# A change to a kernel

A Trainium2 kernel in Tile. Each change is traced through the code before it is run; then its result is given, and at the end why.

## The inputs

From the reference program:

~~~python
D_MODEL = 1024
BATCH = 1
SEQ = 1024
DEPTH = 1
DEC_BATCH = 8
DEC_SEQ = 8
PAST_LEN = 8192
PAGE_SIZE = 128
SSD_EXPAND = 2
SSD_WIDTH = SSD_EXPAND * D_MODEL
SSD_HEAD_DIM = 64
SSD_HEADS = SSD_WIDTH // SSD_HEAD_DIM
SSD_GROUPS = 8
SSD_HEADS_PER_GROUP = SSD_HEADS // SSD_GROUPS
SSD_STATE = 128
SSD_CONV = 4
SSD_CHUNK = 128
SSD_CONV_DIM = SSD_WIDTH + 2 * SSD_GROUPS * SSD_STATE
S5_WIDTH = D_MODEL
S5_GROUP_SIZE = 16
S5_GROUPS = S5_WIDTH // S5_GROUP_SIZE
S5_STATE = 64
DT_MIN = 0.001
DT_MAX = 0.1
NORM_EPS = 1e-6
PROJ_SIZES = (SSD_WIDTH, SSD_CONV_DIM, SSD_HEADS, S5_WIDTH, S5_WIDTH, D_MODEL, D_MODEL)
PROJ_DIM = sum(PROJ_SIZES)
kernel_name = 'hybrid_ssd_s5_gated_decode_step'
_first_inputs = setup_inputs
_narrow_inputs = setup_inputs
~~~

The reference program's inputs, by name, type and shape:

~~~text
x_prompt: float32 [1, 1024, 1024]
x_sample: float32 [8, 8, 1024]
state_conv: float32 [1, 8, 3, 4096]
state_ssm: float32 [1, 8, 32, 64, 128]
state_s5_re: float32 [1, 8, 64, 64]
state_s5_im: float32 [1, 8, 64, 64]
norm_w: float32 [1, 1024]
w_in: float32 [1, 1024, 10272]
conv_w: float32 [1, 4, 4096]
conv_b: float32 [1, 4096]
dt_bias: float32 [1, 32]
A_log: float32 [1, 32]
D_ssd: float32 [1, 32]
ssd_norm_w: float32 [1, 2048]
w_down_ssd: float32 [1, 2048, 1024]
lam_re: float32 [1, 64, 64]
lam_im: float32 [1, 64, 64]
log_dt: float32 [1, 64]
B_re: float32 [1, 64, 64, 16]
B_im: float32 [1, 64, 64, 16]
C_re: float32 [1, 64, 16, 64]
C_im: float32 [1, 64, 16, 64]
D_s5: float32 [1, 1024]
w_glu: float32 [1, 1024, 1024]
b_glu: float32 [1, 1024]
w_down_s5: float32 [1, 1024, 1024]
w_out: float32 [1, 1024, 1024]
final_norm_w: float32 [1024]
~~~

## The kernel

This version passes the check below. Parts that the changes do not touch are left out, as marked.

~~~python
import math
from contextlib import ExitStack
from itertools import chain
import numpy as np
import concourse.bacc as bacc
import concourse.bass as bass
import concourse.tile as tile
from concourse import mybir
from concourse.bass_utils import run_bass_kernel_spmd
F32 = mybir.dt.float32
F32R = mybir.dt.float32r
I32 = mybir.dt.int32
AF = mybir.ActivationFunctionType
ALU = mybir.AluOpType
MUL, ADD, SUB, MAX, MIN = ALU.mult, ALU.add, ALU.subtract, ALU.max, ALU.min
P = 128
TOK = 1088
BLOCKS = ((0, 512), (512, 288), (800, 288))
HALF, QTR = 544, 272
RAW, SQ = 4, 5
EARLY = 5
RATE_S5, RATE_SSD = 1.55, 1.65
WARM = 8
EPS = 1e-6
NOSYNC = mybir.DependencyInfo(mybir.DependencyClass.NoSync, mybir.DependencyReason.DATA)
NEG = -1e30
STORES = {3: ((0, 2), (2, 4), (4, 6), (6, 8)), 5: ((0, 1), (5, 6), (1, 3), (6, 7), (3, 5), (7, 8))}
W_GLU, W_DS5, W_DSSD, W_OUT = 80, 88, 96, 112
C_ID, C_TRI, C_NEG, C_STRI, C_SNEG, C_SBLK, C_SB8, C_EYE, C_ONE, C_R4, C_S3 = 0, 128, 256, 384, 448, 512, 576, 584, 600, 728, 732
NCONST = 736
K_NW, K_CW, K_CB, K_SNW, K_BG, K_DS, K_D5, K_DTB, K_AL, K_FW = 0, 8, 136, 168, 184, 192, 208, 216, 248, 280
NPACK = 288
class Ordered:
    def __init__(self, tc, engine):
        self.tc, self.engine, self.last, self.filler = tc, engine, None, None
    def __getattr__(self, name):
        f = getattr(self.engine, name)
        def call(*args, **kw):
            ins = f(*args, **kw).ins
            if self.last is not None:
                self.tc.add_manual_dep(ins, self.last.name, NOSYNC, reason="order")
            self.last = ins
            if self.filler:
                filler, self.filler = self.filler, None
                next(filler, None)
                self.filler = filler
        return call
class Kernel:
    def __init__(self, ctx, tc, a):
        self.ctx, self.tc, self.a, self.nc = ctx, tc, a, tc.nc
        self.n = 0
        self.pe = Ordered(tc, tc.nc.tensor)
        self.sync0 = Ordered(tc, tc.nc.sync)
        self.side = []
        self.credit = 0.0
        self.sums = None
    def pool(self, name, side=None, **kw):
        p = self.tc.tile_pool(name=name, bufs=1, side=side, reuse_waits="tile", **kw)
        return p
    def name(self, s):
        self.n += 1
        return f"{s}_{self.n}"
    def t(self, pool, shape, tag, bufs=1, dt=F32):
        return pool.tile(shape, dt, tag=tag, bufs=bufs, name=self.name(tag))
    def mm(self, *args, **kw):
        self.pe.matmul(*args, **kw)
    def tr(self, *args):
        self.pe.transpose(*args)
    def psum(self, tag):
        bufs = {"d": 3, "t": 2, "y": 2, "s": 1}[tag]
        return self.pp.tile([P, 512], F32, tag=tag, bufs=bufs, name=self.name("ps" + tag))
    def rsqrt_steps(self, pool, v, shape, tag, V):
        y = self.t(pool, shape, tag + "y")
        w = self.t(pool, shape, tag + "w")
        V.tensor_scalar(y.bitcast(I32), v.bitcast(I32), 1, None, op0=ALU.logical_shift_right)
        yield y
        V.tensor_scalar(y.bitcast(I32), y.bitcast(I32), -1, 0x5F3759DF, op0=MUL, op1=ADD)
        yield y
        V.tensor_scalar(v, v, -0.5, None, op0=MUL)
        yield y
        for _ in range(3):
            V.tensor_tensor(w, v, y, op=MUL)
            yield y
            V.tensor_tensor(w, w, y, op=MUL)
            yield y
            V.scalar_tensor_tensor(y, w, 1.5, y, op0=ADD, op1=MUL)
            yield y
    def rsqrt(self, pool, v, shape, tag, V=None):
        for y in self.rsqrt_steps(pool, v, shape, tag, V or self.nc.vector):
            pass
        return y
    def weights(self, idx, sync=None, S=None, V=None, width=P):
        nc = self.nc
        raw = self.t(self.wp, [P, 8, width], "raw", 2)
        hi = self.t(self.wp, [P, 8, width], "whi", 2, F32R)
        lo = self.t(self.wp, [P, 8, width], "wlo", 2, F32R)
        (sync or nc.sync).dma_start(raw, self.a["wt"][idx] if idx is not None else self.a["wdt"])
        if S is None:
            self.split((hi, lo, raw), nc.scalar, nc.vector)
        return hi, lo, raw
    @staticmethod
    def split(w, S, V):
        hi, lo, raw = w
        S.copy(hi, raw)
        V.tensor_tensor(lo, raw, hi.bitcast(F32), op=SUB)
    def dense(self, idx, xh, xl, evac, width=P, blocks=BLOCKS, w=None, mid=None):
        wh, wl, _ = w or self.weights(idx, width=width)
        n = 8
        for bi, (b0, nb) in enumerate(blocks):
            ps = self.psum("d")
            for k in range(n):
                if mid and k == 4:
                    mid()
                for j, (l, m) in enumerate(((wh, xh), (wl, xh), (wh, xl))):
                    self.mm(ps[:width, :nb], l[:, k % 8], m[k][:, b0:b0 + nb],
                            start=k == 0 and j == 0, stop=k == n - 1 and j == 2)
            evac(bi, b0, nb, ps[:width, :nb])
            yield nb * len(blocks) / TOK if len(blocks) > 1 else 1
    def drive(self, main, rate=0.0):
        for part in main:
            self.credit += rate * (part or 1)
            while self.credit >= 1:
                self.credit -= 1
                self.stage()
    def stage(self):
        while self.side:
            try:
                next(self.side[0])
                return True
            except StopIteration:
                self.side.pop(0)
        return False
    def flush(self):
        while self.stage():
            pass
        self.credit = 0.0
    def cmul_steps(self, E, tmp, shape, ore, oim, ar, ai, br, bi, tag="cm"):
        for o, x, y, op in ((ore, br, bi, SUB), (oim, bi, br, ADD)):
            t1 = self.t(tmp, shape, tag + "1")
            t2 = self.t(tmp, shape, tag + "2")
            E.tensor_tensor(t1, ar, x, op=MUL)
            yield
            E.tensor_tensor(t2, ai, y, op=MUL)
            yield
            E.tensor_tensor(o, t1, t2, op=op)
            yield
    def cmul(self, *args, **kw):
        for _ in self.cmul_steps(*args, **kw):
            pass
    def setup(self):
# ... lines 151 to 155 left out
        self.dp = ctx.enter_context(self.tc.tile_pool(name="dram", bufs=1, space=bass.MemoryType.DRAM))
        self.cn = self.t(self.cp, [P, NCONST], "cn")
        self.pk = self.t(self.cp, [P, NPACK], "pk")
        cn = self.cn
        self.ident = cn[:, C_ID:C_ID + P]
        self.tri = cn[:, C_TRI:C_TRI + P]
        self.neg = cn[:, C_NEG:C_NEG + P]
        self.ones = cn[:, C_ONE:C_ONE + P]
        self.d = {}
        for nm, sh in (("cs", [32, TOK]), ("yz", [16, P, TOK]), ("ssq", [8, TOK]), ("rs", [8, TOK]),
                       ("sz5", [8, P, TOK]), ("ta", [8, P, TOK]), ("tb", [8, P, TOK]), ("mb", [8, P, TOK])):
            self.d[nm] = [self.dp.tile(sh[1:], F32, tag=f"{nm}{i}", name=f"d_{nm}{i}") for i in range(sh[0])] \
                if len(sh) == 3 else self.dp.tile(sh, F32, tag=nm, name=f"d_{nm}")
    def zt(self):
        return self.t(self.sg, [P, 512], "zt", 3)
    def norm_in(self, tiles, dst, V, params):
        nc, a, pk = self.nc, self.a, self.pk
        S, G = Ordered(self.tc, nc.scalar), Ordered(self.tc, nc.gpsimd)
        sync = self.sync0
        self.hh = [self.t(self.hp, [P, TOK], f"hh{k}", dt=F32R) for k in range(8)]
        self.hl = [self.t(self.hp, [P, TOK], f"hl{k}", dt=F32R) for k in range(8)]
        ws, bank, raw = {}, {}, {}
        W = HALF // 4
        nw = lambda k: pk[:, K_NW + k:K_NW + k + 1]
        sl = lambda h: slice(HALF * h, HALF * h + HALF)
        part = lambda h, b: slice(HALF * h + QTR * b, HALF * h + QTR * b + QTR)
        def weight(j, cuts=(0, 8)):
            ws[j] = [self.t(self.wp, [P, 8, P], tag, 2, dt) for tag, dt in (("whi", F32R), ("wlo", F32R), ("raw", F32))]
            for k in zip(cuts, cuts[1:]):
                sync.dma_start(ws[j][2][:, slice(*k)], a["wt"][tiles[j]][:, slice(*k)])
                yield
        def weight_split(j, k0, k1):
            wh, wl, wr = (x[:, k0:k1] for x in ws[j])
            S.copy(wh, wr)
            V.tensor_tensor(wl, wr, wh.bitcast(F32), op=SUB)
        def product(j, h, k):
            wh, wl, _ = ws[j]
            for b in range(2):
                if k == 0:
                    bank[j, h, b] = self.psum("tdyddtyd"[4 * h + 2 * (j % 2) + b])
                for i, (l, m) in enumerate(((wh, self.hh), (wl, self.hh), (wh, self.hl))):
                    self.mm(bank[j, h, b][:, :QTR], l[:, k], m[k][:, part(h, b)], start=k + i == 0, stop=k == 7 and i == 2)
        def pair(j, h, lag):
            for k in range(8 + lag):
# ... lines 200 to 203 left out
                for jj, kk in ((j, k), (j + 1, k - lag)):
                    if kk == 7:
                        for b in range(2):
                            ps = bank[jj, h, b][:, :QTR]
                            if jj < RAW:
                                raw[jj, h, b] = self.t(p0, [P, QTR], "z", 8)
                                S.copy(raw[jj, h, b], ps)
                            else:
                                self.silu_evac(dst[jj], HALF * h + QTR * b, ps)
                yield
        def some(g, n):
            for _ in range(n):
                next(g, None)
        with ExitStack() as st:
# ... lines 218 to 223 left out
            for _ in range(WARM):
                self.mm(acc[0][:, :P], wu, wu, start=True, stop=True)
            xr, sq, half = {}, {}, {}
            rsb = self.t(p0, [P, TOK], "rsb")
            def load(h, k):
                xr[h, k] = self.t(p0, [P, HALF], "x", 16)
                sync.dma_start(xr[h, k], a["xt"][:, k, sl(h)])
            def split_hi(k, h):
                S.activation(self.hh[k][:, sl(h)], xr[h, k], AF.Copy, scale=nw(k))
            def split_lo(k, h):
                V.scalar_tensor_tensor(self.hl[k][:, sl(h)], xr[h, k], nw(k), self.hh[k][:, sl(h)].bitcast(F32), op0=MUL, op1=SUB)
            def square(k, h, E):
                t = sq[h, k] = self.t(p0, [P, HALF], "sq", SQ)
                if E is S:
                    S.activation(t, xr[h, k], AF.Square)
                else:
                    E.tensor_tensor(t, xr[h, k], xr[h, k], op=MUL)
            def add(k, h):
                if k == 0 and h:
                    acc[h] = self.psum("s")
                for j in range(4):
                    self.mm(acc[h][32 * j:32 * j + 32, :W], on, sq[h, k][:, W * j:W * j + W], start=k == 0, stop=k == 7)
            def norms(h):
                v = self.t(p0, [P, W], "v")
                V.tensor_scalar(v, acc[h][:, :W], 1.0 / 1024, EPS, op0=MUL, op1=ADD)
                rs = self.rsqrt(p0, v, [P, W], "r", V)
                half[h] = self.t(p0, [P, 4, W], "sq", SQ)
                V.tensor_tensor(half[h], rs.unsqueeze(1).to_broadcast([P, 4, W]),
                                self.cn[:, C_R4:C_R4 + 4].unsqueeze(2).to_broadcast([P, 4, W]), op=MUL)
            def spread(h, b):
                ps = self.psum("s")
                self.mm(ps[:, :QTR], self.ones, half[h][:, 2 * b:2 * b + 2].rearrange("p j w -> p (j w)"), start=True, stop=True)
                S.copy(rsb[:, part(h, b)], ps[:, :QTR])
            def gates(h, js):
                todo = []
                for j in js:
                    for b in range(2):
                        z, th = raw[j, h, b], self.zt()[:, :QTR]
                        G.tensor_tensor(z, z, rsb[:, part(h, b)], op=MUL)
                        S.activation(th, z, AF.Tanh, scale=0.5)
                        todo.append((z, th, dst[j][:, part(h, b)]))
                        if len(todo) > 1:
                            gate(*todo.pop(0))
                        yield
                gate(*todo.pop())
            def gate(z, th, out):
                V.scalar_tensor_tensor(z, th, 1.0, z, op0=ADD, op1=MUL)
                sync.dma_start(out, z)
            def finish(h):
                def scale(k):
                    (G if h and k % 2 else V).tensor_tensor(xr[h, k], xr[h, k], rsb[:, sl(h)], op=MUL)
                scale(0)
                scale(1)
                for k in range(8):
                    if k < 6:
                        scale(k + 2)
                    split_hi(k, h)
                    split_lo(k, h)
                    yield
            w0 = weight(0, (0, 2, 8))
            sync.dma_start(pk[:, :8], a["pk"][:, :8])
            next(w0)
            load(0, 0)
# ... lines 287 to 289 left out
            for k in range(2, 8):
                load(0, k)
            sync.dma_start(self.cn, a["cn"])
            sync.dma_start(pk[:, 8:], a["pk"][:, 8:])
            for k in range(8):
                load(1, k)
# ... lines 296 to 305 left out
            for k in range(8):
                square(k, 0, S if k in (3, 5, 7) else G)
            for k in range(8):
                split_hi(k, 1)
# ... lines 310 to 312 left out
            A = pair(0, 0, 2)
# ... lines 314 to 323 left out
            A = pair(0, 1, 2)
            for k in range(10):
# ... lines 326 to 331 left out
                if k == 7:
                    for kk in range(4, 8):
                        square(kk, 1, S if kk % 2 else G)
                    weight_split(2, 0, 2)
                    weight_split(2, 2, 8)
# ... lines 337 to 340 left out
            A = pair(2, 0, 4)
# ... lines 342 to 351 left out
            A = pair(2, 1, 4)
# ... lines 353 to 367 left out
        V.filler = None
# ... lines 369 to 371 left out
    def decays(self, p):
        nc, pk, cn = self.nc, self.pk, self.cn
        V, S = nc.vector, nc.scalar
        W = 288
        keep = lambda nm, w=W: self.t(p, [P, w], nm)
        self.dt, self.ncs, self.dec = keep("dt"), keep("ncs"), keep("dec")
        self.etot, self.etots = keep("etot", 256), keep("etots", 256)
        if True:
            dts = self.t(p, [32, 1115], "xc", 8)
            b1, b2 = (self.t(p, [P, TOK], "ysb", 2) for _ in range(2))
# ... lines 382 to 385 left out
            for c in range(9):
                n = P if c < 8 else 64
                self.tr(ps[:n, c * 32:(c + 1) * 32], dts[:, c * P:c * P + n], self.ident[:32, :32])
            dt = self.dt
            bc = lambda c0: pk[:, c0:c0 + 32].unsqueeze(1).to_broadcast([P, 9, 32])
            v3 = lambda x: x.rearrange("p (c h) -> p c h", h=32)
            v, e, s = (b1[:, W * j:W * j + W] for j in range(3))
            s2, q, da = (b2[:, W * j:W * j + W] for j in range(3))
            nc.gpsimd.memset(v[64:, 256:], 0.0)
            V.tensor_tensor(v3(v)[:, :8], v3(ps[:, :W])[:, :8], bc(K_DTB)[:, :8], op=ADD)
            V.tensor_tensor(v[:64, 256:], ps[:64, 256:W], pk[:64, K_DTB:K_DTB + 32], op=ADD)
            V.scalar_tensor_tensor(e, v, -1.0, v, op0=MUL, op1=MAX)
            S.activation(e, e, AF.Exp, scale=-1.0)
# ... lines 399 to 408 left out
            ea = self.t(p, [P, 256], "xdt", 2)[:, :32]
            S.activation(ea, pk[:, K_AL:K_AL + 32], AF.Exp)
            V.scalar_tensor_tensor(v3(da), v3(dt), -1.0, ea.unsqueeze(1).to_broadcast([P, 9, 32]), op0=MUL, op1=MUL)
            dab = self.t(p, [64, 8, 32], "xdt", 2)
            V.tensor_tensor(dab, cn[:64, C_SB8:C_SB8 + 8].unsqueeze(2).to_broadcast([64, 8, 32]),
                            da[:64, 256:].unsqueeze(1).to_broadcast([64, 8, 32]), op=MUL)
            for _ in range(7):
                yield
            row = self.t(p, [32, 1115], "xc", 8)[:, :TOK]
            for c0 in (0, 4):
                ps = self.psum("y")
                for c in range(4):
                    cc = c0 + c
                    self.mm(ps[:32, c * P:(c + 1) * P], da[:, cc * 32:(cc + 1) * 32], self.tri, start=True, stop=True)
                V.tensor_copy(row[:, c0 * P:c0 * P + 512], ps[:32])
            ps = self.psum("s")
            self.mm(ps[:32, :64], da[:64, 256:], cn[:64, C_STRI:C_STRI + 64], start=True, stop=True)
            V.tensor_copy(row[:, 1024:], ps[:32, :64])
            nc.sync.dma_start(self.d["cs"], row)
            yield
            cs = self.psum("t")
            self.mm(cs[:, :256], self.tri, da[:, :256], start=True, stop=True)
            V.tensor_scalar(self.ncs[:, :256], cs[:, :256], -1.0, None, op0=MUL)
            css = self.psum("t")
            self.mm(css[:64, :32], cn[:64, C_STRI:C_STRI + 64], da[:64, 256:], start=True, stop=True)
            V.tensor_scalar(self.ncs[:64, 256:], css[:64, :32], -1.0, None, op0=MUL)
            tot = self.psum("y")
            self.mm(tot[:, :256], self.ones, da[:, :256], start=True, stop=True)
            S.activation(self.etot, tot[:, :256], AF.Exp)
            V.tensor_tensor(self.dec[:, :256], tot[:, :256], self.ncs[:, :256], op=ADD)
            tots = self.psum("y")
            self.mm(tots[:64, :32], cn[:64, C_SBLK:C_SBLK + 64], da[:64, 256:], start=True, stop=True)
            V.tensor_tensor(self.dec[:64, 256:], tots[:64, :32], self.ncs[:64, 256:], op=ADD)
            S.activation(self.dec[:, :256], self.dec[:, :256], AF.Exp)
            S.activation(self.dec[:64, 256:], self.dec[:64, 256:], AF.Exp)
            ts = self.psum("s")
            self.mm(ts[:, :256], self.ones[:64], dab.rearrange("p b h -> p (b h)"), start=True, stop=True)
            S.activation(self.etots, ts[:, :256], AF.Exp)
            yield
    def conv_tile(self, p, idx, mt, out):
        nc = self.nc
        V, S, G = nc.vector, nc.scalar, nc.gpsimd
# ... lines 451 to 454 left out
        def evac(bi, b0, nb, ps):
            if bi < 2:
                S.copy(xp[:, 3 + b0:3 + b0 + nb], ps)
            else:
# ... lines 459 to 464 left out
                W = 1112
# ... lines 466 to 472 left out
    def gate_tile(self, p, idx, out):
        nc = self.nc
        sz = self.t(p, [P, TOK], "sz", 3)
        out.append(sz)
        def evac(bi, b0, nb, ps):
            th = self.zt()
            nc.scalar.activation(th[:, :nb], ps, AF.Tanh, scale=0.5)
            nc.vector.scalar_tensor_tensor(sz[:, b0:b0 + nb], th[:, :nb], 1.0, ps, op0=ADD, op1=MUL)
        yield from self.dense(idx, self.hh, self.hl, evac)
    def silu_evac(self, dst, b0, ps, sync=None):
        nc, nb = self.nc, ps.shape[1]
        th = self.zt()
        nc.scalar.activation(th[:, :nb], ps, AF.Tanh, scale=0.5)
        nc.vector.scalar_tensor_tensor(th[:, :nb], th[:, :nb], 1.0, ps, op0=ADD, op1=MUL)
        (sync or nc.sync).dma_start(dst[:, b0:b0 + nb], th[:, :nb])
    def silu_out(self, idx, dst):
        yield from self.dense(idx, self.hh, self.hl, lambda bi, b0, nb, ps: self.silu_evac(dst, b0, ps))
    def tanh_out(self, idx, dst):
        nc = self.nc
        def evac(bi, b0, nb, ps):
            th = self.zt()
            nc.scalar.activation(th[:, :nb], ps, AF.Tanh, scale=0.5)
            nc.sync.dma_start(dst[:, b0:b0 + nb], th[:, :nb])
        yield from self.dense(idx, self.hh, self.hl, evac)
    def ssd(self, p, g, xcs, szs):
        nc, a = self.nc, self.a
        V, S, G = nc.vector, nc.scalar, nc.gpsimd
# ... lines 500 to 506 left out
        def prepare(c):
            smp = c == 8
            L = 64 if smp else P
# ... lines 510 to 513 left out
            if smp:
                xs = []
                for src in (x0, x1, Bc, Cc):
# ... lines 517 to 519 left out
                    xs.append(d)
            else:
                xs = [s[:, cl] for s in (x0, x1, Bc, Cc)]
            pt = self.psum("t")
            for j in range(3):
                self.tr(pt[:L, j * P:(j + 1) * P], xs[j], self.ident)
            self.mm(pt[:L, 384:384 + L], xs[2], xs[3], start=True, stop=True)
            m = self.t(p, [P, 4, L], "msk", 2)
            ng = self.cn[:64, C_SNEG:C_SNEG + 64] if smp else self.neg
            V.tensor_tensor(m[:L], ea[:L], ng.unsqueeze(1).to_broadcast([L, 4, L]), op=ADD)
            for h in range(4):
                S.activation(m[:L, h], m[:L, h], AF.Exp, bias=self.ncs[:L, hc + h:hc + h + 1])
            bt = None if smp else self.t(p, [P, P], "bt", 2)
            if not smp:
                S.copy(bt, pt[:, 256:384])
            xdt = self.t(p, [P, 256], "xdt", 2)
            V.tensor_tensor(h4(xdt[:L]), h4(pt[:L, :256]), self.dt[:L, hc:hc + 4].unsqueeze(2).to_broadcast([L, 4, 64]), op=MUL)
            xd = self.t(p, [P, 256], "xd", 2)
            G.tensor_tensor(h4(xd[:L]), h4(xdt[:L]), self.dec[:L, hc:hc + 4].unsqueeze(2).to_broadcast([L, 4, 64]), op=MUL)
            V.tensor_tensor(m[:L], m[:L], pt[:L, 384:384 + L].unsqueeze(1).to_broadcast([L, 4, L]), op=MUL)
            if c > 0:
                S.activation(ea, ea, AF.Exp)
                G.tensor_tensor(ea, ea, xs[3].unsqueeze(1).to_broadcast([P, 4, L]), op=MUL)
            bx = smp and [stack(h, pt[:, 256:384], xd) for h in range(2)]
            chunk[c] = (L, hc, cl, xs, ea, m, bt, xdt, xd, bx)
        def stack(h, bs, xd):
            own, other, last = (slice(32 * q, 32 * q + 32) for q in (h, 1 - h, 2))
            b3, x3 = self.t(p, [96, P], "b3", 2, F32R), self.t(p, [96, 256], "x3", 2, F32R)
            S.copy(b3[own], bs[own])
            S.copy(b3[last], bs[own])
            V.tensor_tensor(b3[other], bs[own], b3[own].bitcast(F32), op=SUB)
            S.copy(x3[own], xd[own])
            S.copy(x3[other], xd[own])
            V.tensor_tensor(x3[last], xd[own], x3[own].bitcast(F32), op=SUB)
            bx = self.t(p, [96, 4, P], "bx", 2, F32R)
            V.tensor_tensor(bx, b3.bitcast(F32).unsqueeze(1).to_broadcast([96, 4, P]),
                            self.cn[:96, C_S3:C_S3 + 4].unsqueeze(2).to_broadcast([96, 4, P]), op=MUL)
            return bx, x3
        def outputs(c):
            L, hc, cl, xs, ea, m, bt, xdt, xd, bx = chunk[c]
            smp = c == 8
            if not smp:
                sp = self.psum("s")
                self.mm(sp[:, :256], bt, xd, start=True, stop=True)
                new = self.t(p, [P, 256], "st", 2)
                if c == 0:
                    V.tensor_copy(new, sp[:, :256])
                else:
                    V.tensor_tensor(h4(new), h4(state[0]), self.etot[:, hc:hc + 4].unsqueeze(2).to_broadcast([P, 4, 64]), op=MUL)
                    V.tensor_tensor(new, new, sp[:, :256], op=ADD)
            for q in range(2):
# ... lines 571 to 573 left out
                for h, o in two:
                    self.mm(o, xdt[:L, hs(h)], m[:L, h], start=True, stop=c == 0)
                if smp:
                    for b in range(8):
                        for h, o in two:
                            self.mm(o[:, 8 * b:8 * b + 8], s0[:, b, hs(h)], ea[:, h, 8 * b:8 * b + 8], start=False, stop=b == 7)
                elif c > 0:
                    for h, o in two:
                        self.mm(o, state[0][:, hs(h)], ea[:, h], start=False, stop=True)
                V.scalar_tensor_tensor(ys[q][:, cl], xs[q], self.pk[:, K_DS + 2 * g + q:K_DS + 2 * g + q + 1], yp[:, :L], op0=MUL, op1=ADD)
            if not smp:
                state[0] = new
# ... lines 586 to 589 left out
            s4 = s0.rearrange("p b (h q) -> p b h q", h=4)
            G.tensor_tensor(s4, s4, et.unsqueeze(3).to_broadcast([P, 8, 4, 64]), op=MUL)
        def round_(r):
            bx, x3 = chunk[8][-1][r]
            for tag, b in (("s", 0), ("t", 2)):
                sp = self.psum(tag)
                for j in range(2):
                    self.mm(sp[:, 256 * j:256 * j + 256], bx[:, b + j], x3, start=True, stop=True)
                sv = s0[:, 4 * r + b:4 * r + b + 2].rearrange("p b q -> p (b q)")
                V.tensor_tensor(sv, sv, sp, op=ADD)
# ... lines 600 to 618 left out
        def sums():
            ps = self.psum("s")
            for j in range(4):
                for q in range(2):
                    self.mm(ps[32 * j:32 * j + 32, :272], self.ones[:, :32], xcs[q][:, 272 * j:272 * j + 272], start=q == 0, stop=q == 1)
            r = self.zt()[:, :272]
            S.copy(r, ps[:, :272])
            for j in range(4):
                nc.sync.dma_start(self.d["ssq"][g:g + 1, 272 * j:272 * j + 272], r[32 * j:32 * j + 1])
        self.sums = sums
    def s5_params(self, p, px, V):
        nc, a = self.nc, self.a
        G = nc.gpsimd
# ... lines 632 to 685 left out
        yield
        mag, magm1 = yield from exp(ar, 64, "ex2", True)
        two_pi = 2 * np.pi
        c1 = 6.28125
        c2 = float(np.float32(np.floor((two_pi - c1) * 2 ** 22) / 2 ** 22))
        c3 = float(np.float32(two_pi - c1 - c2))
        def reduce(x):
            n = tm("rn", 32)
            V.tensor_scalar(n, x, 1.0 / two_pi, 12582912.0, op0=MUL, op1=ADD)
            yield
            V.tensor_scalar(n, n, 12582912.0, None, op0=SUB)
            yield
            for c in (c1, c2, c3):
                V.scalar_tensor_tensor(x, n, -c, x, op0=MUL, op1=ADD)
                yield
# ... lines 701 to 705 left out
        V.tensor_scalar(h, ang, 0.5, None, op0=MUL)
        yield
        V.tensor_tensor(h2, h, h, op=MUL)
# ... lines 709 to 714 left out
        V.scalar_tensor_tensor(sn, sn, 1.0, h, op0=ADD, op1=MUL)
# ... lines 716 to 722 left out
        V.scalar_tensor_tensor(sin, cs, 1.0, sn, op0=ADD, op1=MUL)
        yield
        V.tensor_scalar(sin, sin, 2.0, None, op0=MUL)
# ... lines 726 to 728 left out
        V.tensor_scalar(cos, cm1, 1.0, None, op0=ADD)
        yield
        a_re, a_im = tm("a_re"), tm("a_im")
        V.tensor_tensor(a_re, mag, cos, op=MUL)
        yield
        V.tensor_tensor(a_im, mag, sin, op=MUL)
# ... lines 735 to 741 left out
        V.tensor_tensor(den, lr, lr, op=MUL)
        yield
        V.tensor_tensor(t2, li, li, op=MUL)
        yield
        V.tensor_tensor(den, den, t2, op=ADD)
# ... lines 747 to 755 left out
        yield from self.cmul_steps(V, px, [P, 32], cf[:, :32], cf[:, 32:], m_re, a_im[:, :32], il[:, :32], il[:, 32:])
        b3 = lambda x, n=16: x.unsqueeze(2).to_broadcast([P, 32, n])
        self.bb = self.t(p, [P, 2, 32, 16], "bb")
        yield from self.cmul_steps(V, px, [P, 32, 16], self.bb[:, 0], self.bb[:, 1], b3(cf[:, :32]), b3(cf[:, 32:]), bp[:, 0], bp[:, 1])
# ... lines 760 to 798 left out
    def u_tile(self, p, i):
        nc = self.nc
        S = nc.scalar
        ub = self.t(p, [P, 8, 136], "ub", 1)
        def evac(bi, b0, nb, ps):
            npr = min(nb, 1024 - b0)
            S.copy(ub[:, :, 8 + b0 // 8:8 + (b0 + npr) // 8], ps[:, :npr].rearrange("p (c j) -> p j c", j=8))
            if npr < nb:
                S.copy(ub[:, :, 0:8], ps[:, npr:].rearrange("p (c j) -> p j c", j=8))
                nc.sync.dma_start(self.ud[i].rearrange("(j k) g c -> (k g) j c", j=8), ub)
        yield from self.dense(48 + i, self.hh, self.hl, evac)
    def s5(self, p):
        nc, a = self.nc, self.a
        V, S, G = nc.vector, nc.scalar, nc.gpsimd
        B = [dict() for _ in range(9)]
        def kernels(i):
# ... lines 815 to 817 left out
            gd = self.dp.tile([P, 240], F32, tag=f"gd{i}", name=f"d_gd{i}")
            C4 = lambda x: x.unsqueeze(2).to_broadcast([P, 4, 9, 16])
            A4 = lambda x, n: x.unsqueeze(3).to_broadcast([P, 4, n, 16])
            cc = self.cp5[:, :, ps4]
            CA = self.t(p, [P, 2, 4, 9, 16], "CA", 3)
# ... lines 823 to 836 left out
            Bs = b["Bs"] = self.t(p, [P, 2, 4, 8, 16], "Bs")
            B4 = lambda x: x.unsqueeze(2).to_broadcast([P, 4, 8, 16])
            self.cmul(G, p, [P, 4, 8, 16], Bs[:, 0], Bs[:, 1], A4(apr[:, 0], 8), A4(apr[:, 1], 8), B4(bb[:, 0]), B4(bb[:, 1]))
            yield
            kp = self.psum("t")
            for q in range(4):
                for r in range(2):
                    self.mm(kp[32 * q:32 * q + 32, :P], bd[:, r, q], CAf[:, r, q, :P], start=r == 0, stop=r == 1)
            gb = self.t(p, [P, 240], "gb")
            G.memset(gb[:, :112], 0.0)
            V.scalar_tensor_tensor(gb[:, 112:128], self.cn[:, C_EYE:C_EYE + 16], self.pk[:, K_D5 + i:K_D5 + i + 1], kp[:, :16], op0=MUL, op1=ADD)
            V.tensor_copy(gb[:, 128:], kp[:, 16:P])
            nc.sync.dma_start(gd, gb)
# ... lines 850 to 859 left out
        def inputs(i):
            b = B[i]
            ps4 = slice(4 * i, 4 * i + 4)
            U = b["U"] = self.t(p, [P, 8, 136], "U", 2)
            nc.sync.dma_start(U, self.ud[i])
            tb = self.t(p, [P, 2, 4, 8, 16], "tb")
            X4 = lambda x: x.unsqueeze(3).to_broadcast([P, 4, 8, 16])
            Y4 = lambda x: x.unsqueeze(2).to_broadcast([P, 4, 8, 16])
            self.cmul(G, p, [P, 4, 8, 16], tb[:, 0], tb[:, 1], X4(self.e16[:, 0, ps4]), X4(self.e16[:, 1, ps4]),
                      Y4(self.e1[:, 0, ps4]), Y4(self.e1[:, 1, ps4]))
# ... lines 870 to 872 left out
            for q2 in range(2):
                for r in range(2):
                    ps = self.psum("y")
                    for qq in range(2):
                        q = 2 * q2 + qq
                        for e in range(2):
                            self.mm(ps[64 * e:64 * e + 64, 136 * qq:136 * qq + 136], b["bT"][:, r, q, 64 * e:64 * e + 64],
                                    U[:, 2 * q + e], start=True, stop=True)
                    S.copy(bs[:, r, 2 * q2:2 * q2 + 2].rearrange("p q c -> p (q c)"), ps[:, :272])
                yield
# ... lines 883 to 890 left out
            for q in range(4):
                r8 = self.r8[:, 4 * i + q:4 * i + q + 1].to_broadcast([P, P])
                for r in range(2):
                    V.tensor_tensor_scan(sc[:, r, q], r8, br[:, r, q], 0.0, op0=MUL, op1=ADD)
# ... lines 895 to 900 left out
            G.tensor_copy(self.fin[:, :, ps4, 8], Sb[:, :, :, 136])
            a8 = lambda r: self.ap[:, r, ps4, 8].unsqueeze(2).to_broadcast([P, 4, 8])
            s0 = self.st0[:, :, ps4]
            fs = self.t(p, [P, 2, 4, 8], "fs")
# ... lines 905 to 907 left out
        def outputs(i):
# ... lines 909 to 911 left out
            for q in range(4):
                ps = [self.psum("y") for _ in range(2)]
                for e in range(2):
                    self.mm(ps[e][:, :136], Tp[:, 2 * q + e], U[:, 2 * q + e], start=True, stop=False)
                for r in range(2):
                    for e in range(2):
                        rs = slice(64 * e, 64 * e + 64)
                        self.mm(ps[e][:, :136], CAf[rs, r, q, 16:], Sb[rs, r, q, :136], start=False, stop=r == 1)
                for e in range(2):
                    S.copy(yb[:, 2 * q + e], ps[e][:, :136])
                yield
            nc.sync.dma_start(self.yd[i], yb)
        def run(g, n=99):
            for _, _ in zip(range(n), g):
                yield
# ... lines 927 to 946 left out
    def gelu_tile(self, p, i):
        nc = self.nc
        V, S = nc.vector, nc.scalar
        yl = self.t(p, [P, 8, 136], "yl", 2)
        nc.sync.dma_start(yl, self.yd[i].rearrange("(i k) g c -> (k g) i c", i=8))
        yg = self.t(p, [P, TOK], "yg", 1)
        S.activation(yg[:, :1024].rearrange("p (c j) -> p j c", j=8), yl[:, :, 8:], AF.Gelu_apprx_tanh)
        S.activation(yg[:, 1024:].rearrange("p (c j) -> p j c", j=8), yl[:, :, :8], AF.Gelu_apprx_tanh)
        S.copy(self.yh[i], yg)
        V.tensor_tensor(self.yl[i], yg, self.yh[i].bitcast(F32), op=SUB)
    def glu(self, p, gh, gl):
        nc, pk = self.nc, self.pk
        V, S, G = nc.vector, nc.scalar, nc.gpsimd
        bh = self.t(p, [P, 8], "bh")
        V.tensor_scalar(bh, pk[:, K_BG:K_BG + 8], 0.5, None, op0=MUL)
        for m in range(8):
            sz = self.t(p, [P, TOK], "sz", 2)
            nc.sync.dma_start(sz, self.d["sz5"][m])
            y = self.t(p, [P, TOK], "y", 1)
            G.tensor_tensor(y, self.yh[m].bitcast(F32), self.yl[m].bitcast(F32), op=ADD)
            G.tensor_tensor(sz, sz, y, op=MUL)
            def evac(bi, b0, nb, ps):
                sl = slice(b0, b0 + nb)
                t = self.zt()[:, :nb]
                S.activation(t, ps, AF.Tanh, scale=0.5, bias=bh[:, m:m + 1])
                V.scalar_tensor_tensor(t, t, 1.0, sz[:, sl], op0=ADD, op1=MUL)
                S.activation(gh[m][:, sl], t, AF.Copy, scale=0.25)
                V.scalar_tensor_tensor(gl[m][:, sl], t, 0.25, gh[m][:, sl].bitcast(F32), op0=MUL, op1=SUB)
            yield from self.dense(W_GLU + m, self.yh, self.yl, evac)
    def down_s5(self, gh, gl):
        nc = self.nc
        for m in range(8):
            def evac(bi, b0, nb, ps):
                sl = slice(b0, b0 + nb)
                tb = self.zt()[:, :nb]
                nc.sync.dma_start(tb, self.d["tb"][m][:, sl])
                nc.vector.scalar_tensor_tensor(tb, tb, 1.0, ps, op0=ADD, op1=MUL)
                nc.sync.dma_start(self.d["mb"][m][:, sl], tb)
            yield from self.dense(W_DS5 + m, gh, gl, evac)
    def group_norms(self, p):
        nc = self.nc
        V = nc.vector
        v = self.t(p, [P, 68], "gv")
        flat = lambda d: d.rearrange("g t -> (g t)").rearrange("(p c) -> p c", c=68)
        nc.sync.dma_start(v, flat(self.d["ssq"]))
        V.tensor_scalar(v, v, 1.0 / 256, EPS, op0=MUL, op1=ADD)
        r = self.rsqrt(p, v, [P, 68], "gn")
        nc.sync.dma_start(flat(self.d["rs"]), r)
    def yn_block(self, p, t0, hs, ls):
        nc = self.nc
        V, S = nc.vector, nc.scalar
        for k in range(16):
            if k % 2 == 0:
                rb = self.t(p, [P, HALF], "rb", 2)
                nc.sync.dma_start(rb, self.d["rs"][k // 2:k // 2 + 1, t0:t0 + HALF].partition_broadcast(P).rearrange("p o t -> p (o t)"))
            yz = self.t(p, [P, HALF], "yz", 3)
            nc.sync.dma_start(yz, self.d["yz"][k][:, t0:t0 + HALF])
            V.scalar_tensor_tensor(yz, yz, self.pk[:, K_SNW + k:K_SNW + k + 1], rb, op0=MUL, op1=MUL)
            h, l = self.t(p, [P, HALF], "ynh", 16, F32R), self.t(p, [P, HALF], "ynl", 16, F32R)
            S.copy(h, yz)
            V.tensor_tensor(l, yz, h.bitcast(F32), op=SUB)
            hs.append(h)
            ls.append(l)
            yield
    def down_ssd(self, p, t0, yn, mh, ml):
        nc = self.nc
        V, S = nc.vector, nc.scalar
        for m in range(8):
            ta, mb = self.t(p, [P, HALF], "ta", 2), self.t(p, [P, HALF], "mb", 2)
            nc.sync.dma_start(ta, self.d["ta"][m][:, t0:t0 + HALF])
            nc.sync.dma_start(mb, self.d["mb"][m][:, t0:t0 + HALF])
            ps = [self.psum("d") for _ in range(2)]
            for half in range(2):
                wh, wl, _ = self.weights(W_DSSD + 2 * m + half)
                for q in range(2):
                    qs = slice(QTR * q, QTR * q + QTR)
                    for k in range(8):
                        yh, yl = (c[8 * half + k][:, qs] for c in yn)
                        for j, (l, r) in enumerate(((wh, yh), (wl, yh), (wh, yl))):
                            self.mm(ps[q][:, :QTR], l[:, k], r, start=half + k + j == 0, stop=half == 1 and k == 7 and j == 2)
                    if half == 1:
                        V.scalar_tensor_tensor(ta[:, qs], ta[:, qs], 1.0, ps[q][:, :QTR], op0=ADD, op1=MUL)
                        V.tensor_tensor(ta[:, qs], ta[:, qs], mb[:, qs], op=ADD)
                        S.activation(mh[m][:, qs], ta[:, qs], AF.Copy, scale=0.5)
                        V.scalar_tensor_tensor(ml[m][:, qs], ta[:, qs], 0.5, mh[m][:, qs].bitcast(F32), op0=MUL, op1=SUB)
                    yield
    def out_proj(self, p, t0, mh, ml, last):
        nc, a = self.nc, self.a
        V, S, G = nc.vector, nc.scalar, nc.gpsimd
        xo = [self.t(p, [P, 8, QTR], "xo", 2) for _ in range(2)]
        for q in range(2):
            nc.sync.dma_start(xo[q], a["xt"][:, :, t0 + QTR * q:t0 + QTR * q + QTR])
        acc, rp, rc = [None, None], {}, {}
        W = QTR // 4
        todo = []
        V, S, sync = (Ordered(self.tc, e) for e in (V, S, nc.sync))
        def add(q, m, sq):
            if m == 0:
                acc[q] = self.psum("y")
            for j in range(4):
                self.mm(acc[q][32 * j:32 * j + 32, :W], self.ones[:, :32], sq[:, W * j:W * j + W], start=m == 0, stop=m == 7)
        def norm(q):
            v = self.t(p, [P, W], "fv", 2)
            V.tensor_scalar(v, acc[q][:, :W], 1.0 / 1024, EPS, op0=MUL, op1=ADD)
            for rs in self.rsqrt_steps(p, v, [P, W], "fr", V):
                yield
            ex[q] = self.t(p, [P, 4, W], "fx", 2)
            V.tensor_tensor(ex[q], rs.unsqueeze(1).to_broadcast([P, 4, W]),
                            self.cn[:, C_R4:C_R4 + 4].unsqueeze(2).to_broadcast([P, 4, W]), op=MUL)
        def spread(q):
            rp[q] = self.psum("t")
            self.mm(rp[q][:, :QTR], self.ones, ex[q].rearrange("p j w -> p (j w)"), start=True, stop=True)
        def result(q, n):
            rc[q] = self.zt()
            S.copy(rc[q][:, :QTR], rp[q][:, :QTR])
            for i in range(8):
                fw, o = self.pk[:, K_FW + i:K_FW + i + 1], xo[q][:, i]
                if i < n:
                    V.scalar_tensor_tensor(o, o, fw, rp[q][:, :QTR], op0=MUL, op1=MUL)
                else:
                    G.tensor_scalar(o, o, fw, 1.0, op0=MUL, op1=MUL)
                    G.tensor_tensor(o, o, rc[q][:, :QTR], op=MUL)
            for i in STORES[n]:
                sync.dma_start(a["y"][:, slice(*i), t0 + QTR * q:t0 + QTR * q + QTR], xo[q][:, slice(*i)])
        ws, ex, first = {}, {}, []
        order = [(m, q) for m in range(8) for q in range(2)]
        if last:
            order[12:] = [(6, 0), (7, 0), (6, 1), (7, 1)]
        for m, q in order:
            if m not in ws:
                ws[m] = self.weights(W_OUT + m)
            def evac(_, b0, nb, ps):
                o = xo[q][:, m]
                V.tensor_tensor(o, o, ps, op=ADD)
                for _ in chain(*first):
                    pass
                sq = self.zt()
                S.activation(sq[:, :nb], o, AF.Square)
                if todo:
                    add(*todo.pop())
                todo.append((q, m, sq))
            def mid():
                add(*todo.pop())
                if m == 6:
                    first.append(norm(0))
                    for _ in zip(range(EARLY), first[0]):
                        pass
            yield from self.dense(None, mh, ml, evac, blocks=((QTR * q, QTR),), w=ws[m], mid=mid if last and m > 5 and q else None)
        def end():
            if last:
                spread(0)
                result(0, 3)
            add(*todo.pop())
            for q in (1,) if last else (0, 1):
                for _ in norm(q):
                    pass
                yield
                spread(q)
                result(q, 5)
        self.ending = end()
    def build(self):
        nc, a = self.nc, self.a
        self.setup()
        right, left = ExitStack(), ExitStack()
        self.hp = right.enter_context(self.pool("hT", side="right"))
        self.ud = [self.dp.tile([P, 8, 136], F32, tag=f"ud{i}", name=f"d_ud{i}") for i in range(8)]
        self.yd = [self.dp.tile([P, 8, 136], F32, tag=f"yd{i}", name=f"d_yd{i}") for i in range(8)]
        p = left.enter_context(self.pool("s5", side="left"))
        V = Ordered(self.tc, nc.vector)
        with ExitStack() as sx:
            params = self.s5_params(p, sx.enter_context(self.pool("s5x", side="left")), V)
            start = self.norm_in([56 + m for m in range(6)], self.d["sz5"], V, params)
            next(start)
            self.side = [params]
            self.drive(start, 2)
            for m in range(6, 8):
                self.drive(self.silu_out(56 + m, self.d["sz5"][m]), 10)
            self.flush()
        py = left.enter_context(self.pool("s5y", side="left"))
        for i in range(8):
            if i == 0:
                self.side = [self.s5(py)]
            self.drive(self.u_tile(py, i), RATE_S5 if i else 0.67)
        for m in range(8):
            self.drive(self.tanh_out(64 + m, self.d["ta"][m]), RATE_S5)
        self.flush()
        left.close()
        p = left.enter_context(self.pool("ssd", side="left"))
        self.cso = self.t(p, [P, 32, 9, 3], "cso")
        nc.sync.dma_start(self.cso, a["cst"])
        self.cwh = self.t(p, [P, 160], "cwh")
        nc.vector.tensor_scalar(self.cwh, self.pk[:, K_CW:K_CW + 160], 0.5, None, op0=MUL)
        dec = self.decays(p)
        for _ in range(3):
            next(dec)
        self.side = [dec]
        for g in range(8):
            xcs, szs = [], []
            for j in range(4):
                self.drive(self.conv_tile(p, 6 * g + j, (2 * g, 2 * g + 1, 16 + g, 24 + g)[j], xcs), RATE_SSD)
            for j in range(2):
                self.drive(self.gate_tile(p, 6 * g + 4 + j, szs), RATE_SSD)
            self.flush()
            self.side = [self.ssd(p, g, xcs, szs)]
        nc.sync.dma_start(a["conv"], self.cso)
        for m in range(5):
            self.drive(self.tanh_out(72 + m, self.d["tb"][m]), RATE_SSD)
        self.flush()
        self.sums()
        left.close()
        p = left.enter_context(self.pool("y5", side="left"))
        self.yh = [self.t(p, [P, TOK], f"yh{k}", dt=F32R) for k in range(8)]
        self.yl = [self.t(p, [P, TOK], f"yl{k}", dt=F32R) for k in range(8)]
        with ExitStack() as st:
            p = st.enter_context(self.pool("y5x", side="left"))
            for k in range(8):
                self.gelu_tile(p, k)
            for m in range(5, 8):
                self.drive(self.tanh_out(72 + m, self.d["tb"][m]))
        right.close()
        pg = right.enter_context(self.pool("y5g", side="right"))
        gh = [self.t(pg, [P, TOK], f"gh{k}", dt=F32R) for k in range(8)]
        gl = [self.t(pg, [P, TOK], f"gl{k}", dt=F32R) for k in range(8)]
        with ExitStack() as st:
            self.drive(self.glu(st.enter_context(self.pool("glu", side="left")), gh, gl))
        left.close()
        p = left.enter_context(self.pool("yn", side="left"))
        self.group_norms(p)
        yn = [], []
        self.side = [self.yn_block(p, 0, *yn)]
        self.drive(self.down_s5(gh, gl), 0.75)
        self.flush()
# ... lines 1179 to 1194 left out
def _consts():
# ... lines 1196 to 1202 left out
    same = j[:, None] // 8 == j[None, :] // 8
# ... lines 1204 to 1210 left out
    c[:96, C_S3:C_S3 + 4] = (i[:96] % 32)[:, None] // 8 == np.arange(4)[None, :]
    c[:, C_R4:C_R4 + 4] = i[:, None] == 32 * np.arange(4)[None, :]
    return c
_PERM = (np.arange(8)[:, None, None] * 128 + np.arange(8)[None, None, :] * 16 + np.arange(16)[None, :, None]).reshape(-1)
def _tiles(w):
    K, M = w.shape
    return w.reshape(K // P, P, M // P, P).transpose(2, 1, 0, 3)
def _pairs(v):
    r = v.reshape((32, 2) + v.shape[1:])
    return np.ascontiguousarray(r.transpose((1, 2, 0) + tuple(range(3, r.ndim))).reshape((P, 32) + v.shape[2:]))
def host_in(x_prompt, x_sample, state_conv, state_ssm, state_s5_re, state_s5_im, norm_w, w_in,
# ... lines 1222 to 1236 left out
    col = lambda v: np.asarray(v).reshape(-1, P).T
    pk = np.zeros((P, NPACK), np.float32)
    pk[:, K_NW:K_NW + 8] = col(f(norm_w)[0])
    pk[:, K_CW:K_CW + 128] = f(conv_w)[0].reshape(4, 32, P).transpose(2, 1, 0).reshape(P, 128)
    pk[:, K_CB:K_CB + 32] = col(f(conv_b)[0])
    pk[:, K_SNW:K_SNW + 16] = col(f(ssd_norm_w)[0])
    pk[:, K_BG:K_BG + 8] = col(f(b_glu)[0][_PERM])
    pk[:, K_DS:K_DS + 16] = col(np.repeat(f(D_ssd)[0], 64))
    pk[:, K_D5:K_D5 + 8] = col(f(D_s5)[0])
    pk[:, K_FW:K_FW + 8] = col(f(final_norm_w))
    pk[:, K_DTB:K_DTB + 32] = f(dt_bias)[0][None]
    pk[:, K_AL:K_AL + 32] = f(A_log)[0][None]
    grp = lambda v: _pairs(f(v)[0])
    s5p = np.stack([grp(lam_re), grp(lam_im), _pairs(np.repeat(f(log_dt)[0][:, None], 64, axis=1))], axis=1)
# ... lines 1251 to 1257 left out
    xt = x.T.reshape(8, P, TOK).transpose(1, 0, 2)
    return {"wt": wt, "wdt": wdt, "xt": xt, "cn": _consts(), "pk": pk, "cst": cst, "s0": s0,
            "s5p": s5p, "s5b": s5b, "s5c": s5c, "s5s": s5s}
_OUTS = {"y": (P, 8, TOK), "conv": (P, 32, 9, 3), "ssm_p": (8, P, 256), "ssm_s": (8, P, 8, 256), "s5o": (P, 2, 32, 9)}
def host_out(r):
    y = np.asarray(r["y"]).transpose(2, 1, 0).reshape(TOK, 1024)
    cv = np.asarray(r["conv"]).transpose(2, 3, 1, 0).reshape(9, 3, 4096)
    sp = np.asarray(r["ssm_p"]).transpose(0, 2, 1).reshape(1, 1, 32, 64, P)
    ss = np.asarray(r["ssm_s"]).transpose(2, 0, 3, 1).reshape(1, 8, 32, 64, P)
    s5 = np.asarray(r["s5o"]).reshape(2, 64, 2, 32, 9).transpose(2, 4, 3, 0, 1).reshape(2, 9, 64, 64)
    c = np.ascontiguousarray
    return (c(y[:1024].reshape(1, 1024, 1024)), c(y[1024:].reshape(8, 8, 1024)), c(cv[:1][None]), c(sp),
            c(s5[0, 8:][None]), c(s5[1, 8:][None]), c(cv[1:][None]), c(ss), c(s5[0, :8][None]), c(s5[1, :8][None]))
def build(tc, nc, a, **kw):
    with ExitStack() as ctx:
        Kernel(ctx, tc, a).build(**kw)
def kernel(**inputs):
    arrays = {k: np.ascontiguousarray(v) for k, v in host_in(**inputs).items()}
    nc = bacc.Bacc("TRN2", target_bir_lowering=False, num_devices=1)
    a = {k: nc.dram_tensor(k, v.shape, mybir.dt.from_np(v.dtype), kind="ExternalInput").ap() for k, v in arrays.items()}
    for k, s in _OUTS.items():
        a[k] = nc.dram_tensor(k, s, F32, kind="ExternalOutput").ap()
    with tile.TileContext(nc) as tc:
        build(tc, nc, a)
    r = run_bass_kernel_spmd(nc, [arrays], core_ids=[0])
    return host_out(r.results[0])
~~~

## The check

Each version is built for the chip and then run in the instruction-level simulator with its race detector on. The run must end, and the outputs must be finite and agree with the reference within bounds. A version can fail by a data race, a semaphore race, a deadlock, NaN or inf, wrong values, a read of memory that it has not written, or a refusal by the build. The simulator fills memory that was never written with NaN and refuses most reads of bytes that still belong to an earlier tile. Tile gives a tile its slot at its first write; tiles of one tag take their slots in the order in which the code first writes them, while other ready work may be reordered; a deadlock over slots is found when the kernel is built. The race detector takes semaphore waits and drains, with what follows from them, as order. Queue order serves between TensorE's matmuls and transposes, except in the row-tile case below; on another engine it does not order a compute instruction's write after an earlier compute instruction's read, whatever the distance. It also counts as data races, when nothing orders them, two engines on one PSUM bank and 32-partition quadrant, reads included; two matmuls from different row tiles of one tiling mode into one bank and quadrant; and two Pool instructions in which different Q7 cores both read or both write the same 16 partitions, the cores being counted from each operand's start partition. A wait on an engine's compute instruction covers its earlier compute instructions. Most reads of SBUF or PSUM bytes last written under another tensor's name are refused, padding included.

## Change 1, to the kernel above

~~~diff
--- before.py
+++ after.py
@@ -24,7 +24,7 @@
 EPS = 1e-6
 NOSYNC = mybir.DependencyInfo(mybir.DependencyClass.NoSync, mybir.DependencyReason.DATA)
 NEG = -1e30
-STORES = {3: ((0, 2), (2, 4), (4, 6), (6, 8)), 5: ((0, 1), (5, 6), (1, 3), (6, 7), (3, 5), (7, 8))}
+STORES = {2: ((0, 2), (2, 4), (4, 6), (6, 8)), 5: ((0, 1), (5, 6), (1, 3), (6, 7), (3, 5), (7, 8))}
 W_GLU, W_DS5, W_DSSD, W_OUT = 80, 88, 96, 112
 C_ID, C_TRI, C_NEG, C_STRI, C_SNEG, C_SBLK, C_SB8, C_EYE, C_ONE, C_R4, C_S3 = 0, 128, 256, 384, 448, 512, 576, 584, 600, 728, 732
 NCONST = 736
@@ -1039,7 +1039,9 @@
         acc, rp, rc = [None, None], {}, {}
         W = QTR // 4
         todo = []
-        V, S, sync = (Ordered(self.tc, e) for e in (V, S, nc.sync))
+        sync = Ordered(self.tc, nc.sync)
+        if last:
+            V, S = Ordered(self.tc, V), Ordered(self.tc, S)
         def add(q, m, sq):
             if m == 0:
                 acc[q] = self.psum("y")
@@ -1048,27 +1050,25 @@
         def norm(q):
             v = self.t(p, [P, W], "fv", 2)
             V.tensor_scalar(v, acc[q][:, :W], 1.0 / 1024, EPS, op0=MUL, op1=ADD)
-            for rs in self.rsqrt_steps(p, v, [P, W], "fr", V):
-                yield
-            ex[q] = self.t(p, [P, 4, W], "fx", 2)
-            V.tensor_tensor(ex[q], rs.unsqueeze(1).to_broadcast([P, 4, W]),
-                            self.cn[:, C_R4:C_R4 + 4].unsqueeze(2).to_broadcast([P, 4, W]), op=MUL)
+            for rs[q] in self.rsqrt_steps(p, v, [P, W], "fr", V):
+                yield
         def spread(q):
             rp[q] = self.psum("t")
-            self.mm(rp[q][:, :QTR], self.ones, ex[q].rearrange("p j w -> p (j w)"), start=True, stop=True)
+            for j in range(4):
+                self.mm(rp[q][:, W * j:W * j + W], self.cn[:, C_R4 + j:C_R4 + j + 1].to_broadcast([P, P]), rs[q], start=True, stop=True)
         def result(q, n):
+            for i in range(n):
+                o = xo[q][:, i]
+                V.scalar_tensor_tensor(o, o, self.pk[:, K_FW + i:K_FW + i + 1], rp[q][:, :QTR], op0=MUL, op1=MUL)
             rc[q] = self.zt()
             S.copy(rc[q][:, :QTR], rp[q][:, :QTR])
-            for i in range(8):
-                fw, o = self.pk[:, K_FW + i:K_FW + i + 1], xo[q][:, i]
-                if i < n:
-                    V.scalar_tensor_tensor(o, o, fw, rp[q][:, :QTR], op0=MUL, op1=MUL)
-                else:
-                    G.tensor_scalar(o, o, fw, 1.0, op0=MUL, op1=MUL)
-                    G.tensor_tensor(o, o, rc[q][:, :QTR], op=MUL)
+            for i in range(n, 8):
+                o = xo[q][:, i]
+                G.tensor_scalar(o, o, self.pk[:, K_FW + i:K_FW + i + 1], 1.0, op0=MUL, op1=MUL)
+                G.tensor_tensor(o, o, rc[q][:, :QTR], op=MUL)
             for i in STORES[n]:
                 sync.dma_start(a["y"][:, slice(*i), t0 + QTR * q:t0 + QTR * q + QTR], xo[q][:, slice(*i)])
-        ws, ex, first = {}, {}, []
+        ws, rs, first = {}, {}, []
         order = [(m, q) for m in range(8) for q in range(2)]
         if last:
             order[12:] = [(6, 0), (7, 0), (6, 1), (7, 1)]
@@ -1095,7 +1095,7 @@
         def end():
             if last:
                 spread(0)
-                result(0, 3)
+                result(0, 2)
             add(*todo.pop())
             for q in (1,) if last else (0, 1):
                 for _ in norm(q):
~~~

### Trace

1. The hunks.
- Hunk 1: the `STORES` key 3 becomes 2, with the same column pairs.
- Hunk 2: in `out_proj`, `V` and `S` are wrapped in `Ordered` only when `last`. `sync` is always wrapped.
- Hunk 3: `norm` drops the `fx` tile and keeps the rsqrt result (tag `fry`, bufs 1) as `rs[q]`. `spread` becomes four matmuls into one `t` PSUM tile, columns `W*j`, with W = 272 // 4 = 68. The stationary operand is a broadcast column of `cn`. In `result`, the vector loop moves before the `S.copy` into a `zt` tile (bufs 3), and the GpSimd loop follows it. `ex` is replaced by `rs`.
- Hunk 4: `result(0, 3)` becomes `result(0, 2)`.

2. Store table. The calls are `result(0, 2)` and `result(q, 5)`, and both keys exist. Key 2 covers rows 0 to 8 in pairs. Vector scales rows 0 and 1, GpSimd scales rows 2 to 7, and each store reads rows written earlier in the code, so Tile makes it wait.

3. Values of the new `spread`. `_consts` sets `c[:, C_R4 + j]` to 1 at partition 32j and 0 elsewhere. The broadcast lhsT has lhsT[k, m] = (k == 32j) for every m, so out[m, w] = rs[32j, w]. `add` writes `acc[q][32*j:32*j+32, :W]` with the sums for tokens `W*j` to `W*j+W`, so partition 32j holds block j. Output columns 0–67, 68–135, 136–203 and 204–271 receive blocks 0 to 3. The old form gave the sum over p of rs[p, w]·(p == 32j), which is the same number. All 128 partitions of `rs` are finite, because all four quadrants of `acc` are written, so the zero weights produce no NaN.

4. Four `start=True` matmuls in one bank. Does a later one spoil an earlier one? The Trainium skill, PSUM — Partial Sum Buffer, states that the first-matmul flag clears the written-bits of the bank and not the data. Each matmul here is a whole group (`start=True, stop=True`) on its own columns, and nothing accumulates afterwards. The 272 columns fit in 512, and all four matmuls use the full 128 rows, so no row tiles are mixed.

5. Is the stationary operand legal? `self.cn[:, C_R4 + j:C_R4 + j + 1].to_broadcast([P, P])` is fp32 in SBUF. Dim 0 steps one row, and the free step is 0 with count 128. `rs[q]` is fp32 [128, 68], so both dtypes match. The Trainium skill, TensorE: Matmul & The Clock Gate, names a column-step range from -1,023 to 1,024 only for the fast weight load, which excludes fp32. On a zero step for an fp32 stationary operand the Trainium skill does not say. The question stays open as a build risk and the printed lines do not decide it.

6. Lifetime of `rs[q]` with one `fry` slot, case `last` false. `end()` runs `norm(0)`, yields, runs `spread(0)` and `result(0, 5)`, then `norm(1)`. The first write of the second `fry` tile needs the release of the first one. Its last readers are the four matmuls of `spread(0)`, which come earlier in code. They need a `t` slot (bufs 2) and nothing from `norm(1)`. No cycle forms. The code that drives `self.ending` (lines 1179 to 1194 of `build`) is left out, so what is interleaved at the `yield` is not known.

7. The same for `last` true. The order ends (6,0), (7,0), (6,1), (7,1).
- The evac of (7,0) adds (0,6) and queues (0,7).
- `mid` of (6,1) adds (0,7), creates `norm(0)` and runs 5 steps.
- The evac of (6,1) drains the remaining steps through `chain(*first)`, so all 12 steps are done. `rs[0]` is bound from the first yield of `rsqrt_steps`.
- `mid` of (7,1) adds (1,6), and its evac queues (1,7).
- `end()` runs `spread(0)`, `result(0, 2)`, `add(1, 7)`, `norm(1)`, `spread(1)`, `result(1, 5)`.

The ordered PE chain places `spread(0)` after the dense matmuls of (7,1). In the vector chain the first `fry` write of `norm(1)` comes after the two `result(0, 2)` ops, which already wait on `spread(0)`. `spread(0)` depends only on vector work that precedes it, so the single slot is free in time. The target `for rs[q] in ...` assigns into the dict defined at `ws, rs, first = {}, {}, []`, before any generator runs.

8. `zt` slots (3) with the copy moved later. In `last`, the squares of (6,1) and (7,1) take slots, and the first is released by `add` in `mid` of (7,1). `rc[0]` is written while the square of (7,1) is still live, which makes two live tiles. Its write waits on the vector reads of `rp[0]`, which need no `zt` slot. `add(1, 7)` follows `spread(0)` on PE and needs only the square, issued on scalar before the copy. `rc[1]` makes at most three live tiles. The order of `zt` first writes in the code is unchanged.

9. Bank `rp[q]` read by two engines. Vector reads it n times and scalar then copies `[:, :QTR]`. The Trainium skill, PSUM — Partial Sum Buffer, counts a read against a read by two engines on one bank and quadrant as a collision. Both reads name the same tile, and Tile serializes same-bank pairs of two engines within a tile, now with the copy behind the vector ops instead of ahead of them. The next `t` tile is a different live tile or waits for this one's release, which depends on all its accessors.

10. The removed `Ordered` chains for `last` false. Those edges are `NOSYNC`, so no semaphore wait goes with them. Data dependencies on `o`, `v`, `y`, `w` and `sq` are still tracked per tile. Can the freedom to reorder close a slot cycle? The tags `fv` (2), `fry` and `frw` (1), `zt`, `d`, `y` and `t` keep their first writes in code order. In steps 6 and 8 every release depends only on work written before the allocation that needs its slot. The removed `fx` op carried the wait from PE to vector. The matmuls now read `rs[q]` directly and get that wait on the last Newton step.

11. GpSimd. Six row pairs replace five for `result(0, 2)`. Each reads `rc[q]` after the copy, and all operands are in SBUF and start at partition 0, so each core keeps its own 16 partitions. SBUF use shrinks by the `fx` tag.

12. Weighing. No fault is certain from the printed lines. The values equal the old ones (step 3), the slots close (steps 6 to 8), and the bank reads are ordered (step 9). The riskiest new access is the zero-step stationary operand in `spread`. Its values are closed by `c[:, C_R4:C_R4 + 4] = i[:, None] == 32 * np.arange(4)[None, :]`, while its acceptance by the build is undecided. A slot deadlock from the unseen driver of `self.ending` ranks below that. The forecast is a pass, with a build refusal as the main alternative.

Verdict before the run: it passes the check (chance of passing: 75 in 100).

### Result

The version passed the check.

## Why change 1 passed

A near version failed with a data race:

~~~text
PsumBankConflict: PSUM bank conflict (core 0): PE WRITE(pst_2689_17305) and the earlier PE WRITE(pst_2689_17305) both use PSUM bank 1, partitions 0-31, and nothing orders them: the earlier instruction is PE instruction #10284 and engine PE is only synchronized with PE instructions through #10207. PSUM collision: two Tensor Engine matmuls from different row tiles (stationary operands at SBUF partitions 0 and 32, tiling mode 32x128) write the same PSUM bank quadrant (partitions 0-127 and 0-127) without ordering. The PE array runs different row tiles of one tiling mode concurrently; on trn2 this is NRT error 1004 (PSUM_COLLISION) at 4 or more fp32 columns per matmul and silently wrong sums at 1 [cut]
~~~

From that version to this one:

~~~diff
--- before.py
+++ after.py
@@ -1056,5 +1056,5 @@
             rp[q] = self.psum("t")
             for j in range(4):
-                self.mm(rp[q][:, W * j:W * j + W], self.ones[32 * j:32 * j + 32], rs[q][32 * j:32 * j + 32], start=True, stop=True)
+                self.mm(rp[q][:, W * j:W * j + W], self.cn[:, C_R4 + j:C_R4 + j + 1].to_broadcast([P, P]), rs[q], start=True, stop=True)
         def result(q, n):
             for i in range(n):
~~~

The riskiest place is the new `spread`, where four matmuls write one `t` tile, so one PSUM bank, in 68-column blocks that together cover 272 columns. The rule comes from the Trainium skill (PSUM — Partial Sum Buffer) and the message agrees with it: two TensorE writes from different row tiles of one tiling mode into one bank and quadrant collide, and queue order does not separate them.

The line that keeps it right is `self.cn[:, C_R4 + j:C_R4 + j + 1].to_broadcast([P, P]), rs[q]`. Both operands start at partition 0 and span 128 partitions, so the four matmuls share one row tile and queue order is enough. The one-hot column picks partition 32j by value, not by slicing.

The near version sliced instead, with `self.ones[32 * j:32 * j + 32]` and `rs[q][32 * j:32 * j + 32]`. That made four row tiles, each writing partitions 0-127 of the same bank. The message names stationary operands at partitions 0 and 32 in tiling mode 32x128, both writing `pst_2689_17305`. These are likely j = 0 and j = 1. The `Ordered` chain on `self.pe` adds only `NOSYNC` edges, and Tile adds no wait between two matmuls that write one tile, so no wait stood between them.

The zero-step fp32 stationary operand was built and simulated; on a chip it is not run.

The trace in hindsight. Step 4 decided the case: "all four matmuls use the full 128 rows, so no row tiles are mixed" is the property that the near version lacked. Step 3 closed the values.

Step 12 ranked the zero-step operand as the riskiest access and did not name the row-tile collision. The result settles the doubt of step 5, since the build accepted that operand; the chip is not run. It also settles the slot doubt of steps 6, 8 and 10, since no deadlock was found.

Step 6 rested on the left-out lines of `build` that drive `self.ending`, and said so. Step 8 counted `zt` slots for `last` true only.

To carry over. When one matmul is split into several that write column blocks of one PSUM tile, check the start partition and height of each stationary operand. Slices at different 32-partition offsets are different row tiles and, in one tiling mode and with nothing ordering them, collide in a shared bank and quadrant, while full 128-row operands need only queue order.
